# Moving the FFN activation and residual-norm transposes from TensorE to VectorE 32×32 block transposes with a DRAM bounce

A Trainium2 kernel in Tile, reviewed for correctness before it was run.

## The reference

~~~python
import jax, jax.numpy as jnp
from jax import lax
import numpy as np
D_MODEL = 2048
BATCH = 1
SEQ = 256
DEPTH = 1
HEAD_DIM = 64
N_Q_HEADS = 16
N_KV_HEADS = 2
GQA_GROUP = N_Q_HEADS // N_KV_HEADS
ATTN_WIDTH = N_Q_HEADS * HEAD_DIM
KV_WIDTH = N_KV_HEADS * HEAD_DIM
WINDOW = 128
BLOCK = 128
ROPE_THETA = 10000.0
HG_HEAD_DIM = 128
HG_HEADS = 8
HG_WIDTH = HG_HEADS * HG_HEAD_DIM
CHUNK = 64
D_FF = 5632
N_BRANCH = 2
EPS = 1e-6
IN_SPLITS = (ATTN_WIDTH, KV_WIDTH, KV_WIDTH, HG_WIDTH, HG_WIDTH, HG_WIDTH, HG_WIDTH, N_BRANCH * D_MODEL)
IN_COLS = sum(IN_SPLITS)
kernel_name = 'hybrid_swa_sink_hgrn2_macaron_layer'
def rmsnorm(x, g):
    xf = x.astype(jnp.float32)
    y = xf * lax.rsqrt(jnp.mean(xf * xf, axis=-1, keepdims=True) + EPS)
    return (y * g.astype(jnp.float32)).astype(x.dtype)
def swiglu(h, w_gu, w_down):
    gate, up = jnp.split(h @ w_gu, 2, axis=-1)
    return (jax.nn.silu(gate) * up) @ w_down
def rope(t, positions):
    half = HEAD_DIM // 2
    inv_freq = ROPE_THETA ** (-jnp.arange(half, dtype=jnp.float32) * 2.0 / HEAD_DIM)
    ang = positions.astype(jnp.float32)[..., None] * inv_freq
    cos = jnp.cos(ang)[:, :, None, :]
    sin = jnp.sin(ang)[:, :, None, :]
    t1, t2 = t[..., :half], t[..., half:]
    return jnp.concatenate([t1 * cos - t2 * sin, t2 * cos + t1 * sin], axis=-1)
def sliding_window_attention(q, k, v, sinks):
    B, S = q.shape[0], q.shape[1]
    nb = S // BLOCK
    qb = q.reshape(B, nb, BLOCK, N_KV_HEADS, GQA_GROUP, HEAD_DIM)
    kb = k.reshape(B, nb, BLOCK, N_KV_HEADS, HEAD_DIM)
    vb = v.reshape(B, nb, BLOCK, N_KV_HEADS, HEAD_DIM)
    def with_prev(t):
        prev = jnp.pad(t, ((0, 0), (1, 0), (0, 0), (0, 0), (0, 0)))[:, :-1]
        return jnp.concatenate([prev, t], axis=2)
    kw, vw = with_prev(kb), with_prev(vb)
    scores = jnp.einsum('bnqkgd,bnskd->bnkgqs', qb, kw) * (HEAD_DIM ** -0.5)
    i = jnp.arange(BLOCK)[:, None]
    j = jnp.arange(2 * BLOCK)[None, :]
    band = (j <= i + BLOCK) & (j > i + BLOCK - WINDOW)
    blk = jnp.arange(nb)[:, None, None]
    valid = band[None] & (blk * BLOCK + j[None] - BLOCK >= 0)
    scores = jnp.where(valid[None, :, None, None], scores, -jnp.inf)
    sink = sinks.astype(jnp.float32).reshape(N_KV_HEADS, GQA_GROUP)[None, None, :, :, None, None]
    m = jnp.maximum(jnp.max(scores, axis=-1, keepdims=True), sink)
    p = jnp.exp(scores - m)
    denom = jnp.sum(p, axis=-1, keepdims=True) + jnp.exp(sink - m)
    out = jnp.einsum('bnkgqs,bnskd->bnqkgd', p / denom, vw)
    return out.reshape(B, S, ATTN_WIDTH)
def hgrn2(q, f_logit, inp, lb):
    B, S = q.shape[0], q.shape[1]
    nc = S // CHUNK
    def heads(t):
        return t.astype(jnp.float32).reshape(B, nc, CHUNK, HG_HEADS, HG_HEAD_DIM).transpose(0, 3, 1, 2, 4)
    f = lb + (1.0 - lb) * jax.nn.sigmoid(f_logit.astype(jnp.float32))
    qh = heads(jax.nn.silu(q.astype(jnp.float32)))
    kh = heads(1.0 - f)
    vh = heads(inp)
    b = jnp.cumsum(heads(jnp.log(f)), axis=3)
    b_ref = b[:, :, :, CHUNK // 2:CHUNK // 2 + 1]
    attn = jnp.einsum('bhncd,bhnsd->bhncs', qh * jnp.exp(b - b_ref), kh * jnp.exp(b_ref - b))
    causal = jnp.tril(jnp.ones((CHUNK, CHUNK), dtype=bool))
    o_intra = jnp.einsum('bhncs,bhnse->bhnce', jnp.where(causal, attn, 0.0), vh)
    b_last = b[:, :, :, -1:]
    upd = jnp.einsum('bhnsd,bhnse->bhnde', kh * jnp.exp(b_last - b), vh)
    decay = jnp.exp(b_last[:, :, :, 0])
    def step(state, xs):
        u_c, d_c = xs
        return d_c[..., None] * state + u_c, state
    s0 = jnp.zeros((B, HG_HEADS, HG_HEAD_DIM, HG_HEAD_DIM), jnp.float32)
    _, s_prev = lax.scan(step, s0, (jnp.moveaxis(upd, 2, 0), jnp.moveaxis(decay, 2, 0)))
    s_prev = jnp.moveaxis(s_prev, 0, 2)
    o_inter = jnp.einsum('bhncd,bhnde->bhnce', qh * jnp.exp(b), s_prev)
    o = o_intra + o_inter
    return o.transpose(0, 2, 3, 1, 4).reshape(B, S, HG_HEADS, HG_HEAD_DIM)
def setup_inputs(seed: int = 0) -> dict:
    key = jax.random.key(seed)
    ks = jax.random.split(key, 20)
    def w(k, shape, fan_in):
        return jax.random.normal(k, shape, jnp.float32) * (fan_in ** -0.5)
    def gain(k, shape):
        return 1.0 + 0.05 * jax.random.normal(k, shape, jnp.float32)
    return {
        'x': jax.random.normal(ks[0], (BATCH, SEQ, D_MODEL), jnp.float32),
        'positions': jnp.tile(jnp.arange(SEQ, dtype=jnp.int32)[None, :], (BATCH, 1)),
        'lb_table': 0.1 * jax.random.normal(ks[1], (DEPTH + 1, HG_WIDTH), jnp.float32),
        'ffn1_norm': gain(ks[2], (DEPTH, D_MODEL)),
        'ffn1_w_gu': w(ks[3], (DEPTH, D_MODEL, 2 * D_FF), D_MODEL),
        'ffn1_w_down': w(ks[4], (DEPTH, D_FF, D_MODEL), D_FF),
        'mix_norm': gain(ks[5], (DEPTH, D_MODEL)),
        'w_in': w(ks[6], (DEPTH, D_MODEL, IN_COLS), D_MODEL),
        'q_norm': gain(ks[7], (DEPTH, HEAD_DIM)),
        'k_norm': gain(ks[8], (DEPTH, HEAD_DIM)),
        'sinks': 0.5 * jax.random.normal(ks[9], (DEPTH, N_Q_HEADS), jnp.float32),
        'hg_out_norm': gain(ks[10], (DEPTH, HG_HEAD_DIM)),
        'w_attn_branch': w(ks[11], (DEPTH, ATTN_WIDTH, D_MODEL), ATTN_WIDTH),
        'w_hg_branch': w(ks[12], (DEPTH, HG_WIDTH, D_MODEL), HG_WIDTH),
        'w_out': w(ks[13], (DEPTH, D_MODEL, D_MODEL), D_MODEL),
        'ffn2_norm': gain(ks[14], (DEPTH, D_MODEL)),
        'ffn2_w_gu': w(ks[15], (DEPTH, D_MODEL, 2 * D_FF), D_MODEL),
        'ffn2_w_down': w(ks[16], (DEPTH, D_FF, D_MODEL), D_FF),
    }
def reference(x, positions, lb_table, ffn1_norm, ffn1_w_gu, ffn1_w_down, mix_norm, w_in, q_norm, k_norm,
              sinks, hg_out_norm, w_attn_branch, w_hg_branch, w_out, ffn2_norm, ffn2_w_gu, ffn2_w_down):
    B, S = x.shape[0], x.shape[1]
    lbs = jnp.cumsum(jax.nn.softmax(lb_table.astype(jnp.float32), axis=0), axis=0)
    split_idx = np.cumsum(IN_SPLITS)[:-1].tolist()
    for l in range(DEPTH):
        x = x + 0.5 * swiglu(rmsnorm(x, ffn1_norm[l]), ffn1_w_gu[l], ffn1_w_down[l])
        h = rmsnorm(x, mix_norm[l])
        z = h @ w_in[l]
        a_q, a_k, a_v, g_q, g_f, g_i, g_o, br = jnp.split(z, split_idx, axis=-1)
        qa = rmsnorm(a_q.astype(jnp.float32).reshape(B, S, N_Q_HEADS, HEAD_DIM), q_norm[l])
        ka = rmsnorm(a_k.astype(jnp.float32).reshape(B, S, N_KV_HEADS, HEAD_DIM), k_norm[l])
        va = a_v.astype(jnp.float32).reshape(B, S, N_KV_HEADS, HEAD_DIM)
        y_attn = sliding_window_attention(rope(qa, positions), rope(ka, positions), va, sinks[l]).astype(x.dtype)
        o_hg = hgrn2(g_q, g_f, g_i, lbs[l])
        gate_hg = jax.nn.silu(g_o.astype(jnp.float32)).reshape(B, S, HG_HEADS, HG_HEAD_DIM)
        y_hg = (rmsnorm(o_hg, hg_out_norm[l]) * gate_hg).reshape(B, S, HG_WIDTH).astype(x.dtype)
        gates = jax.nn.sigmoid(br).reshape(B, S, N_BRANCH, D_MODEL)
        merged = gates[:, :, 0] * (y_attn @ w_attn_branch[l]) + gates[:, :, 1] * (y_hg @ w_hg_branch[l])
        x = x + merged @ w_out[l]
        x = x + 0.5 * swiglu(rmsnorm(x, ffn2_norm[l]), ffn2_w_gu[l], ffn2_w_down[l])
    return x
_drawn_inputs = setup_inputs
def setup_inputs(seed=0):
    import zlib
    import numpy as np
    out = dict(_drawn_inputs(seed))
    spreads = {}
    factors = {'lb_table': 8.0,
     'q_norm': 8.0,
     'k_norm': 8.0,
     'sinks': 60.578,
     'hg_out_norm': 3.231,
     'ffn2_norm': 2.951}
    for name, (base, spread) in spreads.items():
        noise = np.random.default_rng([zlib.crc32(name.encode()), seed]).standard_normal(out[name].shape)
        drawn = base * np.exp(spread * noise) if base else spread * noise
        out[name] = __import__('jax').numpy.asarray(drawn.astype(out[name].dtype))
    for name, factor in factors.items():
        out[name] = (out[name] * factor).astype(out[name].dtype)
    return out
~~~

## The kernel before

This version passed the check below.

~~~python
from contextlib import ExitStack
import concourse.bass as bass
import concourse.tile as tile
from concourse import mybir
from concourse._compat import with_exitstack
from concourse.masks import make_identity
F32 = mybir.dt.float32
F32R = mybir.dt.float32r
I32 = mybir.dt.int32
AF = mybir.ActivationFunctionType
ALU = mybir.AluOpType
AX = mybir.AxisListType
P = 128
D = 2048
S = 256
T = S // P
F = 5632
KT = D // P
HD = 64
NQ = 16
NKV = 2
HGW = 1024
HGH = 8
EPS = 1e-6
NEG = -3.0e38
C_Q, C_KV, C_GQ, C_GF, C_GI, C_GO, C_BR = 0, 1024, 1280, 2304, 3328, 4352, 5376
K_REF, K_HEAD, K_TAIL, K_ALL, K_SUMS = 0, 128, 256, 384, 388
K_MADD, K_TRIL, K_MLT, K_MUT, K_HM, K_INVF, K_END = 0, 128, 256, 384, 512, 640, 672
TURN_PIECES = 5
def turn_pieces():
    from fractions import Fraction
    import math
    pi = Fraction(31415926535897932384626433832795028841971693993751, 10**49)
    rest = 1 / (2 * pi)
    out = []
    for _ in range(TURN_PIECES):
        e = math.floor(math.log2(float(rest))) - 11
        n = int(rest / Fraction(2) ** e)
        c = Fraction(n) * Fraction(2) ** e
        out.append(float(c))
        rest -= c
    return out
@with_exitstack
def tile_layer(
    ctx: ExitStack,
    tc: tile.TileContext,
    x, positions, lb_table, ffn1_norm, ffn1_w_gu, ffn1_w_down, mix_norm, w_in, q_norm, k_norm,
    sinks, hg_out_norm, w_attn_branch, w_hg_branch, w_out, ffn2_norm, ffn2_w_gu, ffn2_w_down,
    cst, out,
):
    nc = tc.nc
    x = x[0]
    out = out[0]
    VE, SC, GP, PE = nc.vector, nc.scalar, nc.gpsimd, nc.tensor
    wp = ctx.enter_context(tc.tile_pool(name="wp", bufs=2))
    hp = ctx.enter_context(tc.tile_pool(name="hp", bufs=1))
    s4p = ctx.enter_context(tc.tile_pool(name="s4p", bufs=22))
    t2p = ctx.enter_context(tc.tile_pool(name="t2p", bufs=6))
    cp = ctx.enter_context(tc.tile_pool(name="cp", bufs=1))
    sp = ctx.enter_context(tc.tile_pool(name="sp", bufs=2))
    mmp = ctx.enter_context(tc.tile_pool(name="mmp", bufs=6, space=bass.MemoryType.PSUM))
    trp = ctx.enter_context(tc.tile_pool(name="trp", bufs=2, space=bass.MemoryType.PSUM))
    def s4(name, dtype=F32, shape=(P, 1024)):
        return s4p.tile(list(shape), dtype, name=name, tag="s4")
    def t2(name, shape=(P, 512)):
        return t2p.tile(list(shape), F32, name=name, tag="t2")
    def bank(name):
        return mmp.tile([P, 512], F32, name=name, tag="mm")
    def trb(name):
        return trp.tile([P, 512], F32, name=name, tag="tr")
    last = {}
    def mm(o, lhsT, rhs, start, stop):
        last["mm"] = PE.matmul(o, lhsT=lhsT, rhs=rhs, start=start, stop=stop).ins
    ident = cp.tile([P, P], F32, name="ident")
    make_identity(nc, ident)
    csb = cp.tile([P, K_END], F32, name="csb")
    sums = cp.tile([P, K_SUMS], F32R, name="sums")
    half_neg = cp.tile([P, 32], F32, name="half_neg")
    SC.activation(out=half_neg, in_=ident[:, :32], func=AF.Copy, scale=0.0, bias=-0.5)
    gains = cp.tile([P, 3 * KT + 1], F32, name="gains")
    gcol = {"f1": 0, "mx": KT, "f2": 2 * KT}
    hgg = gains[:, 3 * KT:3 * KT + 1]
    def load_gains(sources, c0, name):
        n = sum(src.shape[1] for src in sources) // P
        nat = s4(f"{name}_nat")[:n, :P]
        r = 0
        for src in sources:
            k = src.shape[1] // P
            nc.sync.dma_start(nat[r:r + k, :], src.rearrange("o (k p) -> (o k) p", p=P))
            r += k
        ps = trb(f"{name}_ps")
        transpose(ps[:, :n], nat)
        VE.tensor_copy(out=gains[:, c0:c0 + n], in_=ps[:, :n])
    def transpose(o, i):
        n = i.shape[0]
        PE.transpose(out=o, in_=i, identity=ident[:n, :n])
    plan, loaded, ready = [], [], []
    def load_next():
        if len(loaded) < len(plan):
            raw = wp.tile([P, 2048], F32, name="w_raw", tag="raw", bufs=4)
            o = 0
            for src, n in plan[len(loaded)][1]:
                dst = raw[:, o:o + n]
                if len(src.shape) == 3:
                    dst = dst.rearrange("p (a b) -> p a b", a=src.shape[1])
                nc.sync.dma_start(dst, src)
                o += n
            loaded.append(raw)
    def split_next():
        i = len(ready)
        if i < len(plan):
            raw = loaded[i]
            hi = wp.tile([P, 2048], F32R, name="w_hi", tag="hi")
            lo = wp.tile([P, 2048], F32R, name="w_lo", tag="lo")
            w = 1024 if i == 0 else 2048
            for c in range(0, 2048, w):
                c = slice(c, c + w)
                last["copy"] = SC.copy(hi[:, c], raw[:, c]).ins
                last["rest"] = VE.tensor_tensor(out=lo[:, c], in0=raw[:, c], in1=hi[:, c].bitcast(F32),
                                                op=ALU.subtract).ins
            ready.append((hi, lo))
    taken = [0]
    def take(name):
        i = taken[0]
        assert plan[i][0] == name
        while len(loaded) < min(i + 5, len(plan)):
            load_next()
        while len(ready) < min(i + 2, len(plan)):
            split_next()
        taken[0] += 1
        return ready[i]
    deferred, queues = [], []
    def tick():
        if deferred:
            deferred.pop(0)()
        for q in queues:
            while q:
                try:
                    next(q[0])
                    break
                except StopIteration:
                    q.pop(0)
    def flush():
        while deferred:
            deferred.pop(0)()
    def nothing():
        pass
    def plan_project(name, w, c0, ncols, nk):
        per = 2048 // ncols
        for kc in range(nk // per):
            src = w[kc * per * P:(kc + 1) * per * P, c0:c0 + ncols].rearrange("(j p) c -> p j c", p=P)
            plan.append((name, [(src, 2048)]))
    def project(name, ncols, nk, xh, xl, near_end=None):
        per = 2048 // ncols
        nb = (ncols + 511) // 512
        wd = min(512, ncols)
        bk = [[bank(f"{name}_{t}_{i}") for i in range(nb)] for t in range(T)]
        chunks = nk // per
        for kc in range(chunks):
            hi, lo = take(name)
            for t in range(T):
                tok = slice(t * P, (t + 1) * P)
                order = [(range(per), [i]) for i in range(nb)] if kc == chunks - 1 else \
                    [([j], range(nb)) for j in range(per)]
                for js, bs in order:
                    for j in js:
                        k = kc * per + j
                        ah, al = xh(k)[:, tok], xl(k)[:, tok]
                        cols = {i: slice(j * ncols + i * 512, j * ncols + i * 512 + wd) for i in bs}
                        for i in bs:
                            mm(bk[t][i][:, :wd], ah, hi[:, cols[i]], k == 0, False)
                            mm(bk[t][i][:, :wd], ah, lo[:, cols[i]], False, False)
                        for i in bs:
                            mm(bk[t][i][:, :wd], al, hi[:, cols[i]], False, k == nk - 1)
                tick()
            if kc == chunks - 3 and near_end is not None:
                near_end()
        flush()
        return bk
    class Normed:
        def __init__(self, name, gain):
            self.name, self.g = name, gains[:, gcol[gain]:gcol[gain] + KT]
            self.hi = hp.tile([P, KT, S], F32R, name=f"{name}_hi", tag="hT_hi")
            self.lo = hp.tile([P, KT, S], F32R, name=f"{name}_lo", tag="hT_lo")
            self.ss = sp.tile([P, T, 4], F32, name=f"{name}_ss", tag="ss")
            self.rstd = sp.tile([P, T], F32, name=f"{name}_rstd", tag="rstd")
        def squares(self, q, pieces):
            for t in range(T):
                junk = s4("junk")
                SC.activation(out=junk[:, :512], in_=pieces[t], func=AF.Square, accum_out=self.ss[:, t, q:q + 1])
        def add(self, q, pieces, kp):
            ps = trb(f"{self.name}_tp")
            for j in range(2):
                for t in range(T):
                    c = (2 * kp + j) * P
                    transpose(ps[:, j * S + t * P:j * S + (t + 1) * P], pieces[t][:, c:c + P])
            k = q * 4 + kp * 2
            for j in range(2):
                a = SC.activation(out=self.hi[:, k + j, :], in_=ps[:, j * S:(j + 1) * S], func=AF.Copy,
                                  scale=self.g[:, k + j:k + j + 1])
            for j in range(2):
                v = VE.scalar_tensor_tensor(out=self.lo[:, k + j, :], in0=ps[:, j * S:(j + 1) * S],
                                            scalar=self.g[:, k + j:k + j + 1],
                                            in1=self.hi[:, k + j, :].bitcast(F32), op0=ALU.mult, op1=ALU.subtract)
            return a, v
        def add_later(self, q, pieces):
            def first():
                self.squares(q, pieces)
                self.add(q, pieces, 0)
            def second():
                self.add(q, pieces, 1)
                if q == 3:
                    self.finish()
            deferred.extend([nothing, first, second])
        def finish(self):
            tot = sp.tile([P, T], F32, name=f"{self.name}_tot", tag="tot")
            VE.tensor_reduce(out=tot, in_=self.ss, axis=AX.X, op=ALU.add)
            VE.tensor_scalar(out=tot, in0=tot, scalar1=1.0 / D, scalar2=EPS, op0=ALU.mult, op1=ALU.add)
            GP.tensor_tensor(out=self.rstd, in0=tot, in1=half_neg[:, :T], op=ALU.pow)
        def xh(self, k):
            return self.hi[:, k, :]
        def xl(self, k):
            return self.lo[:, k, :]
    class Parts:
        def __init__(self, name, nk):
            self.hi = [s4(f"{name}_hi{i}", F32R, (P, 4, S)) for i in range(nk // 4)]
            self.lo = [s4(f"{name}_lo{i}", F32R, (P, 4, S)) for i in range(nk // 4)]
        def xh(self, k):
            return self.hi[k // 4][:, k % 4, :]
        def xl(self, k):
            return self.lo[k // 4][:, k % 4, :]
        def put(self, k, n, ps, gain=None):
            h, l = self.hi[k // 4], self.lo[k // 4]
            k %= 4
            h = h[:, k:k + n, :].rearrange("p a b -> p (a b)")
            l = l[:, k:k + n, :].rearrange("p a b -> p (a b)")
            if gain is None:
                SC.copy(h, ps)
                VE.tensor_tensor(out=l, in0=ps, in1=h.bitcast(F32), op=ALU.subtract)
            else:
                SC.activation(out=h, in_=ps, func=AF.Copy, scale=gain)
                VE.scalar_tensor_tensor(out=l, in0=ps, scalar=gain, in1=h.bitcast(F32),
                                        op0=ALU.mult, op1=ALU.subtract)
    def put_transposed(parts, k0, nat, n, gain=None):
        for kp in range(n // 2):
            put_two(parts, k0, nat, kp, gain)
    def put_two(parts, k0, nat, kp, gain=None):
        ps = trb("put_ps")
        for j in range(2):
            for t in range(T):
                c = (2 * kp + j) * P
                transpose(ps[:, j * S + t * P:j * S + (t + 1) * P], nat[t][:, c:c + P])
        parts.put(k0 + 2 * kp, 2, ps, gain)
    def put_later(parts, k0, nat):
        deferred.extend([nothing, lambda: put_two(parts, k0, nat, 0), lambda: put_two(parts, k0, nat, 1)])
    def plan_ffn(name, w_gu, w_down):
        guv = w_gu.rearrange("d (h f) -> d h f", h=2)
        for g in range(F // 512):
            for kc in range(KT // 2):
                plan.append((f"{name}_gu", [
                    (guv[(kc * 2 + j) * P:(kc * 2 + j + 1) * P, :, g * 512:(g + 1) * 512], 1024)
                    for j in range(2)]))
        for cg in range(2):
            plan_project(f"{name}_d", w_down, cg * 1024, 1024, F // P)
    def ffn(name, h, old, done):
        act = Parts(f"{name}_act", 0)
        for g in range(F // 512):
            act.hi.append(s4(f"{name}_ah", F32R, (P, 4, S)))
            act.lo.append(s4(f"{name}_al", F32R, (P, 4, S)))
            bk = project(f"{name}_gu", 1024, KT, h.xh, h.xl)
            nat = []
            for t in range(T):
                gt, ut = bk[t]
                r = h.rstd[:, t:t + 1]
                sg = t2("sg")
                SC.activation(out=sg, in_=gt, func=AF.Silu, scale=r)
                a = t2("act_nat")
                VE.scalar_tensor_tensor(out=a, in0=ut, scalar=r, in1=sg, op0=ALU.mult, op1=ALU.mult)
                nat.append(a)
            put_later(act, g * 4, nat)
        for cg in range(2):
            project_residual(f"{name}_d", cg, F // P, act, 0.5, old, done)
    def project_residual(name, cg, nk, parts, scale, old, done):
        res = []
        def fetch():
            for i in range(2):
                q = cg * 2 + i
                res.append([])
                for t in range(T):
                    o = t2("old")
                    nc.sync.dma_start(o, old[t * P:(t + 1) * P, q * 512:(q + 1) * 512])
                    res[i].append(o)
        bk = project(name, 1024, nk, parts.xh, parts.xl, fetch)
        for t in range(T):
            for i in range(2):
                VE.scalar_tensor_tensor(out=res[i][t], in0=bk[t][i], scalar=scale, in1=res[i][t],
                                        op0=ALU.mult, op1=ALU.add)
        for i in range(2):
            done(cg * 2 + i, res[i])
    def keep(dst):
        def store(q, pieces):
            for t in range(T):
                nc.scalar.dma_start(dst[t * P:(t + 1) * P, q * 512:(q + 1) * 512], pieces[t])
        return store
    wz = w_in[0]
    plan_ffn("f1", ffn1_w_gu[0], ffn1_w_down[0])
    for name, c, n in (("zf", C_GF, 1024), ("zgq", C_GQ, 1024), ("zgi", C_GI, 1024), ("zkv", C_KV, 256),
                       ("zaq", C_Q, 1024), ("zgo", C_GO, 1024), ("zbA", C_BR, 1024), ("zbA", C_BR + 1024, 1024),
                       ("zbR", C_BR + D, 1024), ("zbR", C_BR + D + 1024, 1024)):
        plan_project(name, wz, c, n, KT)
    for cg in range(2):
        plan_project("pa", w_attn_branch[0], cg * 1024, 1024, 8)
        plan_project("pr", w_hg_branch[0], cg * 1024, 1024, 8)
    for cg in range(2):
        plan_project("po", w_out[0], cg * 1024, 1024, KT)
    plan_ffn("f2", ffn2_w_gu[0], ffn2_w_down[0])
    xin = [[s4("xin")[:, :512] for t in range(T)] for q in range(4)]
    def load_x(q, kp=None):
        c = slice(0, 512) if kp is None else slice(kp * 256, (kp + 1) * 256)
        for t in range(T):
            nc.sync.dma_start(xin[q][t][:, c], x[t * P:(t + 1) * P, q * 512 + c.start:q * 512 + c.stop])
    load_x(0, 0)
    load_gains([ffn1_norm], 0, "g1")
    load_next()
    load_x(0, 1)
    load_next()
    load_x(1)
    load_next()
    load_x(2)
    load_x(3)
    h1 = Normed("h1", "f1")
    a, v = h1.add(0, xin[0], 0)
    with tc.issue_after(a.ins), tc.issue_after(v.ins):
        split_next()
    x1 = tc.dram_tile([S, D], F32, name="x1")
    x2 = tc.dram_tile([S, D], F32, name="x2")
    pos_i = cp.tile([T, P], I32, name="pos_i")
    qg = cp.tile([P, 2, HD], F32, name="qg")
    sink = cp.tile([P, NQ], F32, name="sink")
    def load_small():
        load_gains([mix_norm, ffn2_norm, hg_out_norm], KT, "g2")
        raw = t2("sums_raw")
        nc.sync.dma_start(raw[:, :K_SUMS], cst[:, :K_SUMS])
        VE.tensor_copy(out=sums, in_=raw[:, :K_SUMS])
        nc.sync.dma_start(csb, cst[:, K_SUMS:])
        nc.sync.dma_start(pos_i, positions.rearrange("o (t p) -> (o t) p", t=T))
        nc.sync.dma_start(qg[:, 0, :], q_norm[0].partition_broadcast(P))
        nc.sync.dma_start(qg[:, 1, :], k_norm[0].partition_broadcast(P))
        nc.sync.dma_start(sink, sinks[0].partition_broadcast(P))
    rcos = cp.tile([P, T, 2, 2, 32], F32, name="rcos")
    rsin = cp.tile([P, T, 2, 2, 32], F32, name="rsin")
    def rotary_tables():
        posn = t2("posn")[:T, :P]
        VE.tensor_copy(out=posn, in_=pos_i)
        ps = trb("pos_ps")
        transpose(ps[:, :T], posn)
        posf = sp.tile([P, T], F32, name="posf", tag="posf", bufs=1)
        VE.tensor_copy(out=posf, in_=ps[:, :T])
        yield
        n = T * 32
        ang = t2("ang", (P, n))
        for t in range(T):
            VE.tensor_scalar(out=ang[:, t * 32:(t + 1) * 32], in0=csb[:, K_INVF:K_INVF + 32],
                             scalar1=posf[:, t:t + 1], scalar2=None, op0=ALU.mult)
        a1 = sp.tile([P, n], F32R, name="a1", tag="a1")
        VE.tensor_copy(out=a1, in_=ang)
        a2 = t2("a2", (P, n))
        VE.tensor_tensor(out=a2, in0=ang, in1=a1.bitcast(F32), op=ALU.subtract)
        acc = t2("turns", (P, n))
        pr = t2("pr", (P, n))
        rd = t2("rd", (P, n))
        def reduced(dst, src, big=1.5 * 2.0**23):
            VE.tensor_scalar(out=rd, in0=src, scalar1=big, scalar2=big, op0=ALU.add, op1=ALU.subtract)
            VE.tensor_tensor(out=dst, in0=src, in1=rd, op=ALU.subtract)
        VE.memset(acc, 0.0)
        pieces = turn_pieces()
        for i, a in enumerate((a1.bitcast(F32), a2)):
            for j, c in enumerate(pieces):
                with tc.issue_after(last["rest"]):
                    VE.tensor_scalar(out=pr, in0=a, scalar1=c, scalar2=None, op0=ALU.mult)
                    if i == j == 0:
                        reduced(pr, pr, 1.5 * 2.0**31)
                    reduced(pr, pr)
                    VE.tensor_tensor(out=acc, in0=acc, in1=pr, op=ALU.add)
                yield
        sc = t2("sincos", (P, 2, T, 32))
        reduced(sc[:, 0].rearrange("p a b -> p (a b)"), acc)
        VE.tensor_scalar(out=acc, in0=acc, scalar1=0.25, scalar2=None, op0=ALU.add)
        reduced(sc[:, 1].rearrange("p a b -> p (a b)"), acc)
        SC.activation(out=sc, in_=sc, func=AF.Sin, scale=6.283185307179586)
        for t in range(T):
            for w in range(2):
                gv = qg[:, w, :].rearrange("p (a b) -> p a b", a=2)
                for dst, row in ((rsin, 0), (rcos, 1)):
                    VE.tensor_tensor(out=dst[:, t, w], in0=gv,
                                     in1=sc[:, row, t, :].unsqueeze(1).broadcast_to([P, 2, 32]), op=ALU.mult)
    def start(q, kp):
        with tc.issue_after(last["mm"]), tc.issue_after(last["copy"]):
            h1.add(q, xin[q], kp)
    deferred.extend([lambda q=q, kp=kp: start(q, kp) for q in range(4) for kp in range(2) if q or kp])
    def squares(q):
        with tc.issue_after(last["copy"]):
            h1.squares(q, xin[q])
    deferred.extend([lambda q=q: squares(q) for q in range(4)])
    deferred.extend([h1.finish, load_small])
    def later_tables():
        for _ in range(16):
            yield
        yield from rotary_tables()
    queues.append([later_tables()])
    lbd = tc.dram_tile([2, HGW], F32, name="lbd")
    def lower_bound():
        lbt = s4("lbt", F32, (P, 2, P))[:HGH]
        for i in range(2):
            nc.sync.dma_start(lbt[:, i, :], lb_table[i].rearrange("(h p) -> h p", p=P))
        lmx = s4("lmx")[:HGH, :P]
        VE.tensor_tensor(out=lmx, in0=lbt[:, 0, :], in1=lbt[:, 1, :], op=ALU.max)
        for i in range(2):
            VE.tensor_tensor(out=lbt[:, i, :], in0=lbt[:, i, :], in1=lmx, op=ALU.subtract)
        SC.activation(out=lbt, in_=lbt, func=AF.Exp)
        yield
        VE.tensor_tensor(out=lmx, in0=lbt[:, 0, :], in1=lbt[:, 1, :], op=ALU.add)
        VE.reciprocal(lmx, lmx)
        VE.tensor_tensor(out=lbt[:, 0, :], in0=lbt[:, 0, :], in1=lmx, op=ALU.mult)
        VE.tensor_scalar(out=lbt[:, 1, :], in0=lbt[:, 0, :], scalar1=-1.0, scalar2=1.0, op0=ALU.mult, op1=ALU.add)
        for i in range(2):
            nc.scalar.dma_start(lbd[i].rearrange("(h p) -> h p", p=P), lbt[:, i, :])
        yield
    queues[0].append(lower_bound())
    h2 = Normed("h2", "mx")
    store1 = keep(x1)
    def done1(q, pieces):
        h2.add_later(q, pieces)
        store1(q, pieces)
    ffn("f1", h1, x, done1)
    rstd = h2.rstd
    def zproj(name, ncols):
        return project(name, ncols, KT, h2.xh, h2.xl)
    def gated(name, bk):
        res = []
        for t in range(T):
            o = s4(f"{name}{t}")
            for i in range(2):
                sg = t2("sig")
                SC.activation(out=sg, in_=bk[t][i], func=AF.Sigmoid, scale=rstd[:, t:t + 1])
                VE.scalar_tensor_tensor(out=o[:, i * 512:(i + 1) * 512], in0=bk[t][i], scalar=rstd[:, t:t + 1],
                                        in1=sg, op0=ALU.mult, op1=ALU.mult)
            res.append(o)
        return res
    def scaled(name, bk, func=AF.Copy):
        res = []
        for t in range(T):
            o = s4(f"{name}{t}")
            for i in range(2):
                SC.activation(out=o[:, i * 512:(i + 1) * 512], in_=bk[t][i], func=func, scale=rstd[:, t:t + 1])
            res.append(o)
        return res
    lb, oml = s4("lb"), s4("oml")
    def fetch_bound():
        for i, dst in enumerate((lb, oml)):
            nc.sync.dma_start(dst, lbd[i].partition_broadcast(P))
    deferred.append(fetch_bound)
    fs = scaled("f", zproj("zf", 1024), AF.Sigmoid)
    lhi, llo, kk = [], [], []
    decay = cp.tile([P, HGH, 2], F32, name="decay")
    def forget():
        tiny = 2.0**-63
        for t in range(T):
            f = fs[t]
            VE.tensor_tensor(out=f, in0=f, in1=oml, op=ALU.mult)
            yield
            VE.tensor_tensor(out=f, in0=f, in1=lb, op=ALU.add)
            k = s4(f"k{t}")
            VE.tensor_scalar(out=k, in0=f, scalar1=-1.0, scalar2=1.0, op0=ALU.mult, op1=ALU.add)
            kk.append(k)
            yield
            l = s4(f"logf{t}")
            VE.tensor_scalar(out=l, in0=f, scalar1=tiny, scalar2=None, op0=ALU.max)
            VE.tensor_scalar(out=f, in0=f, scalar1=tiny, scalar2=1.0 / tiny, op0=ALU.min, op1=ALU.mult)
            SC.activation(out=l, in_=l, func=AF.Ln)
            SC.activation(out=f, in_=f, func=AF.Ln)
            yield
            VE.tensor_tensor(out=l, in0=l, in1=f, op=ALU.add)
            lhi.append(s4(f"logf_hi{t}", F32R))
            llo.append(s4(f"logf_lo{t}", F32R))
            SC.copy(lhi[t], l)
            yield
            VE.tensor_tensor(out=llo[t], in0=l, in1=lhi[t].bitcast(F32), op=ALU.subtract)
            yield
        ps = trb("decay_ps")
        for h in range(HGH):
            for t in range(T):
                for l in (lhi, llo):
                    mm(ps[:, 2 * h:2 * h + 2], l[t][:, h * P:(h + 1) * P],
                       sums[:, K_ALL + 2 * t:K_ALL + 2 * t + 2], t == 0 and l is lhi, t == 1 and l is llo)
            yield
        SC.activation(out=decay, in_=ps[:, :2 * HGH].rearrange("p (h c) -> p h c", c=2), func=AF.Exp)
        yield
    queues[0].append(forget())
    qq = gated("gq", zproj("zgq", 1024))
    vv = scaled("gi", zproj("zgi", 1024))
    yh = Parts("yh", 8)
    gates_o = []
    def hgrn():
        qs0 = [s4(f"q0{t}") for t in range(T)]
        ks1 = [s4(f"k1{t}") for t in range(T)]
        for t in range(T):
            for i in range(2):
                c = slice(i * 512, (i + 1) * 512)
                def summed(k):
                    ps = trb("b_ps")
                    mm(ps, sums[:, k:k + P], lhi[t][:, c], True, False)
                    mm(ps, sums[:, k:k + P], llo[t][:, c], False, True)
                    return ps
                for k, src, dst in ((K_HEAD, qq, qs0), (K_TAIL, kk, ks1)):
                    ps, e = summed(k), t2("e0")
                    SC.activation(out=e, in_=ps, func=AF.Exp)
                    VE.tensor_tensor(out=dst[t][:, c], in0=src[t][:, c], in1=e, op=ALU.mult)
                    yield
                ps = summed(K_REF)
                e1, e2 = t2("e1"), t2("e2")
                SC.activation(out=e1, in_=ps, func=AF.Exp)
                SC.activation(out=e2, in_=ps, func=AF.Exp, scale=-1.0)
                VE.tensor_tensor(out=qq[t][:, c], in0=qq[t][:, c], in1=e1, op=ALU.mult)
                yield
                VE.tensor_tensor(out=kk[t][:, c], in0=kk[t][:, c], in1=e2, op=ALU.mult)
                yield
        qT, kT, q0T = [], [], []
        for i in range(2):
            for name, src, dst in (("qT", qq, qT), ("kT", kk, kT), ("q0T", qs0, q0T)):
                o = s4(f"{name}{i}", F32, (P, 4, S))
                dst.append(o)
                for t in range(T):
                    ps = trb(f"{name}_ps")
                    for h in range(4):
                        transpose(ps[:, h * P:(h + 1) * P], src[t][:, i * 512 + h * P:i * 512 + (h + 1) * P])
                    SC.copy(o[:, :, t * P:(t + 1) * P], ps.rearrange("p (h c) -> p h c", h=4))
                    if dst is q0T and t == 0:
                        VE.memset(o[:, :, :64], 0.0)
                    yield
        hm = csb[:, K_HM:K_HM + P].bitcast(I32).unsqueeze(1).broadcast_to([P, 4, P])
        aT = {}
        for t in range(T):
            tok = slice(t * P, (t + 1) * P)
            for i in range(2):
                ps = trb("a_ps")
                for h in range(4):
                    mm(ps[:, h * P:(h + 1) * P], kT[i][:, h, tok], qT[i][:, h, tok], True, True)
                a = s4(f"aT{t}{i}", F32, (P, 4, P))
                VE.memset(a, 0.0)
                VE.copy_predicated(out=a, mask=hm, data=ps.rearrange("p (h c) -> p h c", h=4))
                aT[t, i] = a
                yield
        st = [None]
        st += [s4(f"st{n}", F32, (P, HGH, P)) for n in range(3)]
        def update(n, i, ps):
            pv = ps.rearrange("p (h c) -> p h c", h=4)
            hs = slice(i * 4, (i + 1) * 4)
            if n == 0:
                SC.copy(st[1][:, hs], pv)
            else:
                d = decay[:, hs, n - 1:n].broadcast_to([P, 4, P])
                tmp = t2("decayed", (P, 4, P))
                VE.tensor_tensor(out=tmp, in0=st[n][:, hs], in1=d, op=ALU.mult)
                VE.tensor_tensor(out=st[n + 1][:, hs], in0=pv, in1=tmp, op=ALU.add)
        for i in range(2):
            ps = [trb("u_ps"), trb("u_ps")]
            for h in range(4):
                c = slice(i * 512 + h * P, i * 512 + (h + 1) * P)
                for n in range(2):
                    rows = slice(n * 64, n * 64 + 64)
                    mm(ps[n][:, h * P:(h + 1) * P], ks1[0][rows, c], vv[0][rows, c], True, True)
            for n in range(2):
                update(n, i, ps[n])
            yield
        for i in range(2):
            ps = trb("u_ps")
            for h in range(4):
                c = slice(i * 512 + h * P, i * 512 + (h + 1) * P)
                mm(ps[:, h * P:(h + 1) * P], ks1[1][:64, c], vv[1][:64, c], True, True)
            update(2, i, ps)
            yield
        og = []
        for t in range(T):
            og.append(s4(f"o{t}"))
        for t in range(T):
            for i in range(2):
                ps = trb("o_ps")
                for h in range(4):
                    c = slice(i * 512 + h * P, i * 512 + (h + 1) * P)
                    po = ps[:, h * P:(h + 1) * P]
                    mm(po, aT[t, i][:, h, :], vv[t][:, c], True, False)
                    if t == 0:
                        mm(po, q0T[i][:, h, :P], st[1][:, i * 4 + h, :], False, True)
                    else:
                        for r in range(2):
                            n, half = 2 + r, slice(r * 64, (r + 1) * 64)
                            mm(po[half, :], q0T[i][:, h, n * 64:(n + 1) * 64], st[n][:, i * 4 + h, :], False, True)
                SC.copy(og[t][:, i * 512:(i + 1) * 512], ps)
                yield
        for t in range(T):
            sq = s4("o_sq")
            SC.activation(out=sq, in_=og[t], func=AF.Square)
            ms = sp.tile([P, HGH], F32, name="o_ms", tag="o_ms")
            VE.tensor_reduce(out=ms, in_=sq.rearrange("p (h e) -> p h e", h=HGH), axis=AX.X, op=ALU.add)
            VE.tensor_scalar(out=ms, in0=ms, scalar1=1.0 / P, scalar2=EPS, op0=ALU.mult, op1=ALU.add)
            GP.tensor_tensor(out=ms, in0=ms, in1=half_neg[:, :HGH], op=ALU.pow)
            yield
            yield
            while not gates_o:
                yield
            for h in range(HGH):
                c = slice(h * P, (h + 1) * P)
                with tc.issue_after(last["rest"]):
                    VE.scalar_tensor_tensor(out=og[t][:, c], in0=og[t][:, c], scalar=ms[:, h:h + 1],
                                            in1=gates_o[t][:, c], op0=ALU.mult, op1=ALU.mult)
                if h % 4 == 3:
                    yield
        for i in range(4):
            put_transposed(yh, 2 * i, [o[:, i * 256:(i + 1) * 256] for o in og], 2, hgg)
            yield
    queues[0].append(hgrn())
    kv_bk = zproj("zkv", 256)
    kvs = s4("kv", F32, (P, T, 256))
    for t in range(T):
        SC.activation(out=kvs[:, t, :], in_=kv_bk[t][0][:, :256], func=AF.Copy, scale=rstd[:, t:t + 1])
    qs = scaled("aq", zproj("zaq", 1024))
    ya = Parts("ya", 8)
    def rotate(dst, src, t, which, nh, tmp):
        c = lambda half: rcos[:, t, which, half, :].unsqueeze(1).broadcast_to([P, nh, 32])
        s = lambda half: rsin[:, t, which, half, :].unsqueeze(1).broadcast_to([P, nh, 32])
        a, b = slice(0, 32), slice(32, 64)
        VE.tensor_tensor(out=dst[:, :, a], in0=src[:, :, a], in1=c(0), op=ALU.mult)
        VE.tensor_tensor(out=tmp[:, :, a], in0=src[:, :, b], in1=s(1), op=ALU.mult)
        VE.tensor_tensor(out=dst[:, :, a], in0=dst[:, :, a], in1=tmp[:, :, a], op=ALU.subtract)
        yield
        VE.tensor_tensor(out=dst[:, :, b], in0=src[:, :, b], in1=c(1), op=ALU.mult)
        VE.tensor_tensor(out=tmp[:, :, b], in0=src[:, :, a], in1=s(0), op=ALU.mult)
        VE.tensor_tensor(out=dst[:, :, b], in0=dst[:, :, b], in1=tmp[:, :, b], op=ALU.add)
        yield
    def attention():
        kT = t2("akT", (P, NKV, S))
        kps = trb("akT_ps")
        for t in range(T):
            kr = kvs[:, t, 0:128].rearrange("p (g e) -> p g e", g=NKV)
            sq = t2("k_sq", (P, NKV, HD))
            VE.tensor_tensor(out=sq, in0=kr, in1=kr, op=ALU.mult)
            ms = sp.tile([P, NKV], F32, name="k_ms", tag="k_ms")
            VE.tensor_reduce(out=ms, in_=sq, axis=AX.X, op=ALU.add)
            VE.tensor_scalar(out=ms, in0=ms, scalar1=1.0 / HD, scalar2=EPS, op0=ALU.mult, op1=ALU.add)
            GP.tensor_tensor(out=ms, in0=ms, in1=half_neg[:, :NKV], op=ALU.pow)
            ro = t2("k_rot", (P, NKV, HD))
            tmp = t2("k_tmp", (P, NKV, HD))
            yield from rotate(ro, kr, t, 1, NKV, tmp)
            kd = t2("k_dup", (P, NKV, 2, HD))
            for e in range(2):
                VE.tensor_tensor(out=kd[:, :, e, :], in0=ro, in1=ms.unsqueeze(2).broadcast_to([P, NKV, HD]),
                                 op=ALU.mult)
            yield
            yield
            for g in range(NKV):
                transpose(kps[:, g * S + t * P:g * S + (t + 1) * P], kd[:, g].rearrange("p a b -> p (a b)"))
            yield
        SC.copy(kT, kps.rearrange("p (g s) -> p g s", g=NKV))
        sc = sp.tile([P, T, NQ], F32, name="a_sc", tag="a_sc", bufs=1)
        qT = [s4(f"aqT{i}", F32, (P, 4, S)) for i in range(2)]
        for t in range(T):
            qv = qs[t].rearrange("p (h e) -> p h e", h=NQ)
            sq = s4("q_sq", F32, (P, NQ, HD))
            SC.activation(out=sq, in_=qv, func=AF.Square)
            VE.tensor_reduce(out=sc[:, t], in_=sq, axis=AX.X, op=ALU.add)
            VE.tensor_scalar(out=sc[:, t], in0=sc[:, t], scalar1=HD * EPS, scalar2=None, op0=ALU.add)
            GP.tensor_tensor(out=sc[:, t], in0=sc[:, t], in1=half_neg[:, :NQ], op=ALU.pow)
            yield
            ro = s4("q_rot", F32, (P, NQ, HD))
            yield from rotate(ro, qv, t, 0, NQ, sq)
            yield
            rf = ro.rearrange("p h e -> p (h e)")
            for i in range(2):
                ps = trb("aqT_ps")
                for j in range(4):
                    c = i * 512 + j * P
                    transpose(ps[:, j * P:(j + 1) * P], rf[:, c:c + P])
                SC.copy(qT[i][:, :, t * P:(t + 1) * P], ps.rearrange("p (h c) -> p h c", h=4))
                yield
        madd = csb[:, K_MADD:K_MADD + P].unsqueeze(1).broadcast_to([P, 2, P])
        tril = csb[:, K_TRIL:K_TRIL + P].bitcast(I32).unsqueeze(1).broadcast_to([P, 2, P])
        mlt = csb[:, K_MLT:K_MLT + P].unsqueeze(1).broadcast_to([P, 4, P])
        mut = csb[:, K_MUT:K_MUT + P].unsqueeze(1).broadcast_to([P, 4, P])
        ys = [s4(f"ay{t}") for t in range(T)]
        def weigh(t, hq):
            tok = slice(t * P, (t + 1) * P)
            g = hq // 2
            ss = t2("scores", (P, 4, P))
            w = P if t == 0 else S
            banks = [trb("s_ps"), trb("s_ps")]
            for h in range(2):
                for e in range(2):
                    r = slice(64 * e, 64 * e + 64)
                    hh = hq * 4 + h * 2 + e
                    mm(banks[e][:, h * w:(h + 1) * w], qT[hh // 8][r, (hh // 2) % 4, tok], kT[r, g, 0:w], True, True)
            for e in range(2):
                ps = banks[e]
                dst = ss.rearrange("p (h e) c -> p h e c", e=2)[:, :, e, :]
                if t == 0:
                    VE.tensor_tensor(out=dst, in0=ps[:, :2 * P].rearrange("p (h c) -> p h c", h=2),
                                     in1=madd, op=ALU.add)
                else:
                    p4 = ps.rearrange("p (h b c) -> p h b c", h=2, b=2)
                    VE.tensor_copy(out=dst, in_=p4[:, :, 0, :])
                    VE.copy_predicated(out=dst, mask=tril, data=p4[:, :, 1, :])
            yield
            hs = slice(hq * 4, hq * 4 + 4)
            m = sp.tile([P, 4], F32, name="a_m", tag="a_m", bufs=4)
            VE.tensor_reduce(out=m, in_=ss, axis=AX.X, op=ALU.max)
            VE.tensor_tensor(out=m, in0=m, in1=sc[:, t, hs], op=ALU.mult)
            VE.tensor_tensor(out=m, in0=m, in1=sink[:, hs], op=ALU.max)
            es = sp.tile([P, 4], F32, name="a_es", tag="a_es", bufs=4)
            VE.tensor_tensor(out=es, in0=sink[:, hs], in1=m, op=ALU.subtract)
            SC.activation(out=es, in_=es, func=AF.Exp)
            VE.tensor_scalar(out=m, in0=m, scalar1=-1.0, scalar2=None, op0=ALU.mult)
            den = sp.tile([P, 4], F32, name="a_den", tag="a_den", bufs=4)
            for h in range(4):
                hh = hq * 4 + h
                SC.activation(out=ss[:, h, :], in_=ss[:, h, :], func=AF.Exp, bias=m[:, h:h + 1],
                              scale=sc[:, t, hh:hh + 1], accum_out=den[:, h:h + 1])
            yield
            return t, hq, ss, es, den
        def mix(t, hq, ss, es, den):
            g = hq // 2
            VE.tensor_tensor(out=den, in0=den, in1=es, op=ALU.add)
            VE.reciprocal(den, den)
            ps = trb("pT_ps")
            for h in range(4):
                transpose(ps[:, h * P:(h + 1) * P], ss[:, h, :])
            pT = [t2("pT", (P, 4, P))]
            p3 = ps.rearrange("p (h c) -> p h c", h=4)
            if t == 0:
                SC.copy(pT[0], p3)
            else:
                VE.tensor_tensor(out=pT[0], in0=p3, in1=mut, op=ALU.mult)
                pT.append(t2("pTl", (P, 4, P)))
                VE.tensor_tensor(out=pT[1], in0=p3, in1=mlt, op=ALU.mult)
            yield
            po = trb("pv_ps")
            for h in range(4):
                for tt, p in enumerate(pT):
                    mm(po[:, h * HD:(h + 1) * HD], p[:, h, :], kvs[:, tt, 128 + g * HD:128 + (g + 1) * HD],
                       tt == 0, tt == len(pT) - 1)
            VE.tensor_tensor(out=ys[t][:, hq * 256:(hq + 1) * 256].rearrange("p (h e) -> p h e", h=4),
                             in0=po[:, :256].rearrange("p (h e) -> p h e", h=4),
                             in1=den.unsqueeze(2).broadcast_to([P, 4, HD]), op=ALU.mult)
            yield
        before = None
        for t in range(T):
            for hq in range(4):
                now = yield from weigh(t, hq)
                if before is not None:
                    yield from mix(*before)
                before = now
        yield from mix(*before)
        for i in range(4):
            put_transposed(ya, 2 * i, [y[:, i * 256:(i + 1) * 256] for y in ys], 2)
            yield
    gates_o.extend(gated("go", zproj("zgo", 1024)))
    queues.append([attention()])
    gA, gR = [], []
    for cg in range(2):
        gA.append(scaled(f"gA{cg}", zproj("zbA", 1024), AF.Sigmoid))
    for cg in range(2):
        gR.append(scaled(f"gR{cg}", zproj("zbR", 1024), AF.Sigmoid))
    while any(queues):
        tick()
    mT = Parts("mT", KT)
    for cg in range(2):
        bk = project("pa", 1024, 8, ya.xh, ya.xl)
        for t in range(T):
            for i in range(2):
                c = slice(i * 512, (i + 1) * 512)
                VE.tensor_tensor(out=gA[cg][t][:, c], in0=bk[t][i], in1=gA[cg][t][:, c], op=ALU.mult)
        bk = project("pr", 1024, 8, yh.xh, yh.xl)
        for i in range(2):
            c = slice(i * 512, (i + 1) * 512)
            for t in range(T):
                VE.tensor_tensor(out=gR[cg][t][:, c], in0=bk[t][i], in1=gR[cg][t][:, c], op=ALU.mult)
                VE.tensor_tensor(out=gA[cg][t][:, c], in0=gA[cg][t][:, c], in1=gR[cg][t][:, c], op=ALU.add)
            put_later(mT, cg * 8 + i * 4, [gA[cg][t][:, c] for t in range(T)])
    h3 = Normed("h3", "f2")
    store2 = keep(x2)
    def done2(q, pieces):
        h3.add_later(q, pieces)
        store2(q, pieces)
    for cg in range(2):
        project_residual("po", cg, KT, mT, 1.0, x1, done2)
    ffn("f2", h3, x2, keep(out))
_INS = ['x', 'positions', 'lb_table', 'ffn1_norm', 'ffn1_w_gu', 'ffn1_w_down', 'mix_norm', 'w_in', 'q_norm',
        'k_norm', 'sinks', 'hg_out_norm', 'w_attn_branch', 'w_hg_branch', 'w_out', 'ffn2_norm', 'ffn2_w_gu',
        'ffn2_w_down']
def constants():
    import numpy as np
    c = np.zeros((P, K_END), np.float32)
    i = np.arange(P)
    r, q = i[:, None], i[None, :]
    same = (r // 64) == (q // 64)
    ref = (q // 64) * 64 + 32
    sums = np.zeros((P, K_SUMS), np.float32)
    sums[:, K_REF:K_REF + P] = same * ((r <= q).astype(np.float32) - (r <= ref))
    sums[:, K_HEAD:K_HEAD + P] = same & (r <= q)
    sums[:, K_TAIL:K_TAIL + P] = same & (r > q)
    sums[:, K_ALL + 0] = i >= 64
    sums[:, K_ALL + 3] = i < 64
    c[:, K_MADD:K_MADD + P] = np.where(q <= r, 0.0, NEG)
    c[:, K_TRIL:K_TRIL + P] = q <= r
    c[:, K_MLT:K_MLT + P] = r <= q
    c[:, K_MUT:K_MUT + P] = r > q
    c[:, K_HM:K_HM + P] = same & (r <= q)
    c[:, K_INVF:K_INVF + 32] = (10000.0 ** (-np.arange(32) * 2.0 / HD)).astype(np.float32)
    return np.concatenate([sums, c], axis=1)
def kernel(**inputs):
    import numpy as np
    import concourse.bacc as bacc
    from concourse.bass_utils import run_bass_kernel_spmd
    nc = bacc.Bacc("TRN2", target_bir_lowering=False, num_devices=1)
    arrays, args = {}, []
    for name in _INS + ['cst']:
        a = constants() if name == 'cst' else np.ascontiguousarray(inputs[name])
        arrays[f"in_{name}"] = a
        args.append(nc.dram_tensor(f"in_{name}", a.shape, mybir.dt.from_np(a.dtype), kind="ExternalInput").ap())
    args.append(nc.dram_tensor("out_0", (1, S, D), F32, kind="ExternalOutput").ap())
    with tile.TileContext(nc) as tc:
        tile_layer(tc, *args)
    r = run_bass_kernel_spmd(nc, [arrays], core_ids=[0])
    return r.results[0]["out_0"]
~~~

## The change

The change takes the transposes of the FFN activations and of the h2/h3 norm inputs off TensorE and off the `trp` PSUM banks. VectorE transposes each 32×32 block in place. The blocks are written to a DRAM tile from the GpSimd queue and read back in four 32-partition loads, which put features on partitions. The hi/lo float32r split then reads the result from SBUF, and the deferred work is respaced so that matmuls cover the DMA latency.

~~~diff
--- before.py
+++ after.py
@@ -203,16 +203,27 @@
                                             scalar=self.g[:, k + j:k + j + 1],
                                             in1=self.hi[:, k + j, :].bitcast(F32), op0=ALU.mult, op1=ALU.subtract)
             return a, v
         def add_later(self, q, pieces):
+            turned = []
             def first():
                 self.squares(q, pieces)
-                self.add(q, pieces, 0)
+                turned.append(turn_both(self.name, pieces))
             def second():
-                self.add(q, pieces, 1)
+                k = q * 4
+                x = turned[0].rearrange("p (b q c) -> p b q c", b=8, q=4)
+                VE.tensor_tensor(out=x, in0=x, in1=self.g[:, k:k + 4].unsqueeze(1).unsqueeze(3)
+                                 .broadcast_to([P, 8, 4, 32]), op=ALU.mult)
+                h, l = (y[:, k:k + 4, :].rearrange("p q (b c) -> p b q c", b=8) for y in (self.hi, self.lo))
+                SC.copy(h, x)
+                VE.tensor_tensor(out=l, in0=x, in1=h.bitcast(F32), op=ALU.subtract)
                 if q == 3:
                     self.finish()
-            deferred.extend([nothing, first, second])
+            if q % 2 == 0:
+                self.waiting = second
+                deferred.extend([first])
+            else:
+                deferred.extend([first, nothing, nothing, self.waiting, second])
         def finish(self):
             tot = sp.tile([P, T], F32, name=f"{self.name}_tot", tag="tot")
             VE.tensor_reduce(out=tot, in_=self.ss, axis=AX.X, op=ALU.add)
             VE.tensor_scalar(out=tot, in0=tot, scalar1=1.0 / D, scalar2=EPS, op0=ALU.mult, op1=ALU.add)
@@ -252,8 +263,37 @@
                 transpose(ps[:, j * S + t * P:j * S + (t + 1) * P], nat[t][:, c:c + P])
         parts.put(k0 + 2 * kp, 2, ps, gain)
     def put_later(parts, k0, nat):
         deferred.extend([nothing, lambda: put_two(parts, k0, nat, 0), lambda: put_two(parts, k0, nat, 1)])
+    def turn(name, nat):
+        blocks = t2(f"{name}_blk", (P, 4, 4, 32))
+        VE.transpose(out=blocks, in_=nat.rearrange("p (q j i) -> p j q i", q=4, j=4))
+        there = tc.dram_tile([P, 512], F32, name=f"{name}_dram")
+        GP.dma_start(there, blocks.rearrange("p j q c -> p (j q c)"))
+        res = t2(f"{name}_T", (P, 4, 4, 32))
+        v = there.rearrange("(g i) (j k) -> j i g k", i=32, j=4)
+        for j in range(4):
+            GP.dma_start(res[j * 32:(j + 1) * 32].rearrange("p g q c -> p g (q c)"), v[j])
+        return res
+    def turn_both(name, nats):
+        blocks = s4(f"{name}_blk")
+        for t in range(T):
+            VE.transpose(out=blocks[:, t * 512:(t + 1) * 512].rearrange("p (j q c) -> p j q c", j=4, q=4),
+                         in_=nats[t].rearrange("p (q j i) -> p j q i", q=4, j=4))
+        there = tc.dram_tile([P, 1024], F32, name=f"{name}_dram")
+        GP.dma_start(there, blocks)
+        res = s4(f"{name}_T")
+        v = there.rearrange("(g i) (t j k) -> j i t g k", i=32, j=4, t=T)
+        for j in range(4):
+            GP.dma_start(res[j * 32:(j + 1) * 32].rearrange("p (t g k) -> p t g k", t=T, g=4), v[j])
+        return res
+    def put_turned(parts, k0, t, turned):
+        h, l = parts.hi[k0 // 4], parts.lo[k0 // 4]
+        tok = slice(t * P, (t + 1) * P)
+        h = h[:, :, tok].rearrange("p q (g c) -> p g q c", g=4)
+        l = l[:, :, tok].rearrange("p q (g c) -> p g q c", g=4)
+        SC.copy(h, turned)
+        VE.tensor_tensor(out=l, in0=turned, in1=h.bitcast(F32), op=ALU.subtract)
     def plan_ffn(name, w_gu, w_down):
         guv = w_gu.rearrange("d (h f) -> d h f", h=2)
         for g in range(F // 512):
             for kc in range(KT // 2):
@@ -275,10 +315,11 @@
                 sg = t2("sg")
                 SC.activation(out=sg, in_=gt, func=AF.Silu, scale=r)
                 a = t2("act_nat")
                 VE.scalar_tensor_tensor(out=a, in0=ut, scalar=r, in1=sg, op0=ALU.mult, op1=ALU.mult)
-                nat.append(a)
-            put_later(act, g * 4, nat)
+                nat.append(turn(f"{name}_a", a))
+            deferred.extend([nothing] * 5 + [lambda t=t, g=g, nat=nat: put_turned(act, g * 4, t, nat[t])
+                                             for t in range(T)])
         for cg in range(2):
             project_residual(f"{name}_d", cg, F // P, act, 0.5, old, done)
     def project_residual(name, cg, nk, parts, scale, old, done):
         res = []
~~~

## The check

The check is the build for the chip, then a run in the instruction-level simulator with its race detector on. The run must end, and the outputs must be finite and agree with the reference within bounds. The ways it can end:

A. it passes
B. a data race: two accesses to the same memory (SBUF, PSUM or DRAM) that nothing orders, a PSUM bank conflict among them
C. a semaphore race: a wait that different increments can meet, or an increment or clear that is not ordered with a wait and can change what the wait sees
D. deadlock or hang: instructions wait on each other for ever, whether the build finds the cycle, the simulator stops, or the run times out
E. NaN or inf turns up in an output or on the way
F. wrong values: finite, but they differ from the reference by more than the check allows
G. a read of memory that was never written or still holds another tile's data, or an access out of bounds
H. the build refuses the kernel: no space, an operand or instruction that the hardware rules do not allow, or a check of the builder such as low-precision accumulation
I. the chip stops the program with an error

## The review, before the run

**Index algebra, `turn`.** The block transpose gives `blocks[32g+i, j, q, c] = nat[32g+c, 128q+32j+i]`. The view `"(g i) (j k) -> j i g k"` with k = (q c) = 128 then puts that value at `res[32j+i, g, q, c]`. This is feature 32j+i of chunk q, token 32g+c. `put_turned` views the destination as `"p q (g c) -> p g q c"`, which matches.

**Index algebra, `turn_both`.** The columns are (t j q c). After the reload they are (t g q c), so `b=8` is (t g), and token = 32b+c as in `"p q (b c) -> p b q c"`. The gain `self.g[:, k:k + 4]` varies with q and partition only, which is right. The operands have three free dimensions, within the three 3-D patterns the Trainium skill's DVE scalar-operands page gives for `tensor_tensor`.

**Unwritten reads.** The four j loads cover all 128 partitions and every column of `res`. Both `t` halves of `act` are written.

**Trace order for h2.**
- At the start of `zf` the deferred list is first(q2), first(q3), nothing, nothing, second(q2), second(q3), `fetch_bound`.
- With two ticks per chunk, the seconds are traced at ticks 5 and 6. k=8 is first read in chunk 4, after tick 8.
- h3 in `f2_gu` has the same counts. `self.waiting` is evaluated when the odd call extends the list, so it is the even q's closure.

**Trace order for `act`.** `put_turned` runs at ticks 6 and 7 of the next project. For g=10, k=40 is read only at chunk 20 of `f1_d`.

**Slots, `t2` (6).**
- The worst overlap is the rotary work in project g=1. T0 and T1 are held while `ang`, `a2`, `turns` and `pr` take the other four.
- `rd` waits only for `ang`, which is free once `a2` is written.
- `sincos` comes after both `put_turned` calls.
- In `f1_d` cg=1, the fetch at chunk 19 needs two more slots than are free. The q0 pieces supply them after their squares, transposes and store, all issued early.

**Slots, `s4` (22).**
- `act` holds all 22 when `first` for q0 is traced in `f1_d` cg=1.
- `junk`, blk and T wait for `act.hi[0]` and `act.lo[0]`, which end with chunk 1 of that pass. Those matmuls do not wait on the new tiles.
- The old `junk` tiles had the same wait, so there is no cycle.
- `hT_hi` has one buffer, and h1 is finished before h2's first write.

**Ordering.** The store to `there` and the four loads use a tracked DRAM tile, as `lbd` and `x1` already do. The generated semaphores order store to load, load to `SC.copy`, and slot reuse. Placing all of them on the GpSimd queue gives no completion order by itself, as the skill's DMA page says, but the tracked dependency does. No new PSUM access appears, and `trp` use falls.

**Numerics.** The transpose and DMA move fp32 unchanged. The gain multiply is rounded once in fp32, then split as hi = float32r(x) and lo = x − hi. This is equivalent to the old path. Both outputs are still written as float32r by compute instructions.

**Least trust.** The load in `turn_both`, `GP.dma_start(res[...].rearrange("p (t g k) -> p t g k", ...), v[j])`, walks i(32), t(2), g(4), k(128). The source strides are 1024, 512, 32768 and 1, and i and t could merge on the DRAM side. Every earlier DMA in the kernel needs at most three dimensions, so if four remained here a builder limit could refuse this one.

Smaller build risks are the 4-D operands of the fp32 `VE.transpose` and the repeated `dram_tile` names (`f1_a_dram`, 22 times). The code shows no limit that any of these breaks. The innermost run is a contiguous 512 bytes, and each SBUF operand steps partitions in dim 0 only.

Chances: A 0.55, B 0.03, C 0.01, D 0.06, E 0.01, F 0.05, G 0.02, H 0.26, I 0.01.

Forecast: A

## The result

The version passed the check. It also gave the right result on a Trainium2 chip.

## Which parts matter

Each of these was run through the same check:

- the change without its part at lines 207 to 214 (from `def first():`) of the kernel before: passed the check
- the change without its part at lines 279 to 280 (from `nat.append(a)`) of the kernel before: passed the check

## Why

The version passed, and it also passed with either half put back: once with the old `add_later` body, once with the old `put_later` route for the activations. So neither half needs the other. These runs do not exercise any particular slip, so the reasons below come from reading the code.

**Index algebra.** `VE.transpose` reads `"p (q j i) -> p j q i"` and leaves feature i of block (j, q) on partition 32g+i. The loads gather all g for one j into `res[j * 32:(j + 1) * 32]`. Partition 32j+i then holds feature 32j+i of chunk q. The consumers view their targets as `"p q (g c) -> p g q c"` and `"p q (b c) -> p b q c"`. Swapping q and j in either the block view or the reload would leave every value finite and misplace features (not run).

**DRAM bounce.** Each call makes a fresh `tc.dram_tile`. The store and the four loads are tracked accesses to it, so the loads wait for the store. Being on one GpSimd queue is not what orders them: the Trainium skill's "DMA: Bandwidth & Descriptors" page says two DMAs through one engine are not ordered, and that the ordering an author has is the completion semaphore.

**s4 slots in the second pass of `f1_d`.** This place is tighter than it looks.
- The tag has 22 slots and `act` holds all of them.
- Both `first` closures (q0 and q1) run at ticks 1 and 2, that is, during chunk 0. Eight s4 tiles are therefore traced there: two `junk`, one `blk` and one `T` for each q.
- `act.hi[0]` and `act.lo[0]` cover k=0 to 3, so they end with chunk 1.
- Chunk 1's weights are already split by then, because `take` for chunk 0 runs `while len(ready) < min(i + 2, len(plan))`. The `junk` activations stand behind that split on ScalarE, so chunk 1 can finish.
- The two freed slots suffice. `T` of q0 keeps one until its `second`. The q1 `junk` tiles and `blk`, and then `T` of q1, pass through the other in turn; `T` of q1 is first written after its `blk` has been stored.

If a third `first` stood before the first `second`, at tick 3 or 4, its `junk` would need a slot held by a `T`, or one that `act` frees with chunk 3. The chunk 2 split is already traced by then; taken in strict code order, the chunk 3 split would stand behind that `junk`. The scheduler may reorder ready work, so whether this would deadlock is not settled (not run).

**t2 slots.** In project g=1 the two `T` tiles plus `ang`, `a2`, `turns` and `pr` fill six. `rd` takes the slot of `ang`, whose last read is the subtraction that writes `a2`.

**Deferred order.**
- The list becomes first, first, nothing, nothing, second, second, so the q2 and q3 halves are traced at ticks 5 and 6 of `zf`, in chunk 2. Their first columns, k=8, are read in chunk 4.
- `put_turned` for g=10 comes at ticks 6 and 7 of `f1_d`; k=40 is read in chunk 20.
- `self.waiting` is evaluated when the odd call builds its list, so it names the even closure.
- Padding long enough to place a write after its reader in code order would make the matmul read columns not yet written (not run).

**Numerics.** The moves keep fp32 values. The gain product is rounded once in fp32, and `l` is taken against the same `h`, so hi and lo still sum to the product, up to the rounding of `l` as it is written to float32r.

**Build.** The four-dimensional load in `turn_both` and the 4-D operands of `VE.transpose` were accepted. The runs do not show what limits the builder applies.

## On a chip

The version also gave the right result on a Trainium2 chip, so the block transposes and the GpSimd DMA round trip behaved there as simulated, at least once. Repeatability and speed are open. The skill's SBUF page warns that GpSimd descriptor writing is locked out while VectorE runs a 2-port perf-mode op, which would cost time rather than correctness.

## The review in hindsight

The forecast was right. What decided it was working through the index maps, the tick at which each `second` and `put_turned` is traced, and the slot counts of `t2` and `s4`.

One step was thinner than it should have been: "Those matmuls do not wait on the new tiles." Chunk 1's matmuls need weights split on ScalarE, the same engine that runs the waiting `junk` activations. The line that closes this is `while len(ready) < min(i + 2, len(plan))`, which the review did not cite.

The comfort that the old "`junk` tiles had the same wait" was also incomplete. The new order puts both `first` closures into chunk 0 and adds `blk` and `T` tiles to the same tag, so the two freed slots had to be counted against eight tiles.

The largest doubt, 0.26 on a build refusal, rested chiefly on a limit for the four-dimensional DMA, for which the review cited no code or page. The build accepted the load.

## What to carry to other kernels

When a transpose moves from one engine to a DMA round trip, write out the index map from source to final view and check that every consumer uses the same one. Recount slots for every tag that gains tiles, at the point where the tag is fullest. Include what the in-order engines must issue before the holder can release. Rely on tracked dependencies, not a shared DMA queue, to order a store and the loads that read it back.
